# A change to a kernel

A Trainium2 kernel in raw Bass. Each change is traced through the code before it is run; then its result is given, and at the end why.

## The inputs

From the reference program:

~~~python
D_MODEL = 2048
BATCH = 1
SEQ = 512
DEPTH = 1
CTX_LEN = 256
GRID_W = 64
N_DIR = 2
D_MIX = D_MODEL
SSD_WIDTH = D_MIX // 2
GDN_WIDTH = D_MIX - SSD_WIDTH
SSD_HEAD_DIM = 64
SSD_HEADS = SSD_WIDTH // SSD_HEAD_DIM
SSD_GROUPS = 2
SSD_HEADS_PER_GROUP = SSD_HEADS // SSD_GROUPS
SSD_STATE = 128
SSD_CONV_DIM = SSD_WIDTH + 2 * SSD_GROUPS * SSD_STATE
GDN_HEAD_DIM = 128
GDN_HEADS = GDN_WIDTH // GDN_HEAD_DIM
GDN_CONV_DIM = 3 * GDN_WIDTH
CONV_K = 5
CHUNK = 128
EPS = 1e-6
OFF_XBC = D_MIX
OFF_DT = OFF_XBC + SSD_CONV_DIM
OFF_QKV = OFF_DT + N_DIR * SSD_HEADS
OFF_BETA = OFF_QKV + GDN_CONV_DIM
OFF_ALPHA = OFF_BETA + N_DIR * GDN_HEADS
IN_DIM = OFF_ALPHA + N_DIR * GDN_HEADS
DEPTH_2 = 2
N_MEM = 256
W_MEM = D_MODEL // 4
W_CONV = (D_MODEL - W_MEM) // 2
W_DIFF = D_MODEL - W_MEM - W_CONV
W_MIX = W_CONV + W_DIFF + W_MEM
CONV_GROUP_DIM = 128
CONV_GROUPS = W_CONV // CONV_GROUP_DIM
CONV_WIDTH = 3
DIFF_V_DIM = 128
DIFF_HALF_DIM = 64
MEM_HEAD_DIM = 128
def setup_inputs(seed=0):
    out = dict(first_inputs(seed))
    for name, value in second_inputs(seed + 1).items():
        if name != "x":
            out[name + "_2"] = value
    return out
def setup_inputs(seed=0):
    import zlib
    import numpy as np
    out = dict(_drawn_inputs(seed))
    spreads = {}
    factors = {'c_ctx': 3.634,
     'b_ada': 3.205,
     'conv_ssd_b': 5.177,
     'ssd_d': 3.224,
     'ssd_norm_w': 2.763,
     'gdn_norm_w': 4.775,
     'conv_b_2': 6.095,
     'diff_q_norm_g_2': 7.679,
     'diff_k_norm_g_2': 8.0,
     'lambda_k2_2': 5.373,
     'diff_head_norm_g_2': 7.5,
     'mem_norm_g_2': 8.0,
     'mem_q_norm_g_2': 8.0,
     'mem_k_norm_g_2': 8.0}
    for name, (base, spread) in spreads.items():
        noise = np.random.default_rng([zlib.crc32(name.encode()), seed]).standard_normal(out[name].shape)
        drawn = base * np.exp(spread * noise) if base else spread * noise
        out[name] = jnp.asarray(drawn.astype(out[name].dtype))
    for name, factor in factors.items():
        out[name] = (out[name] * factor).astype(out[name].dtype)
    return out
~~~

## The kernel

This version passes the check below. Parts that the changes do not touch are left out, as marked.

~~~python
import numpy as np
import concourse.bass as bass
from concourse import mybir
from contextlib import ExitStack
F32 = mybir.dt.float32
F32R = mybir.dt.float32r
BF16 = mybir.dt.bfloat16
ACT = mybir.ActivationFunctionType
ALU = mybir.AluOpType
AX = mybir.AxisListType
P = 128
D = 2048
KT = D // P
LAT, CTX = 512, 256
TOK = LAT + CTX
EPS = 1e-6
# ... lines 17 to 35 left out
DH, MH = W_DIFF // P, W_MEM // P
# ... lines 37 to 106 left out
def modulate(nc, dr, cols, ident, x_sb, rs):
# ... lines 108 to 112 left out
    with Phase(nc, "ada") as ph:
        st = Stream(ph, banks=False, uk=KT // 4, deep=4, slots=4)
# ... lines 115 to 126 left out
        squared, var_ready, root_ready, diag_ready, rs_done = (ph.sem(n) for n in ("squared", "var_ready", "root_ready", "diag_ready", "rs_done"))
        c_loaded, rows_loaded, x_loaded = ph.sem("c_loaded"), ph.sem("rows_loaded"), [ph.sem(f"x_loaded{j}") for j in range(2)]
# ... lines 129 to 153 left out
        with nc.Block() as block:
# ... lines 155 to 164 left out
            def _(pool):
                def load(n):
                    src, t = tiles[n]
                    pool.dma_start(xin[:, n % 2, :], src[0, t * P:(t + 1) * P, :]).then_inc(x_loaded[n % 2], 16)
# ... lines 169 to 180 left out
                for n in range(2, len(tiles)):
                    pool.wait_ge(x_turned, 4 * (n - 1))
                    pool.wait_ge(squared, n - 1)
# ... lines 184 to 191 left out
            def _(pe):
# ... lines 193 to 195 left out
                def turn_rows(b, s):
                    pe.wait_ge(row_ready, b + 1)
                    pe.sem_inc(passed, 1)
# ... lines 199 to 201 left out
                def body(b0, j, n, dst):
                    pe.wait_ge(x_loaded[j], (n - j) * 8 + 16)
# ... lines 204 to 209 left out
                    for q in range(BT):
# ... lines 211 to 213 left out
                        for u in range(st.U):
# ... lines 215 to 220 left out
                            mm.then_inc(st.unit_done, 1)
# ... lines 222 to 236 left out
            def _(act):
# ... lines 238 to 243 left out
                def body(b0, j, n, dst):
                    for q in range(BT):
                        first = q == 0 and type(b0) is int and b0 == 0
                        st.split_hi(act, b0 + q, (b0 + (q + 1)) * 16, first=first)
                        if q == 0:
# ... lines 249 to 252 left out
                            act.activation(square[:], xin[:, j, :], ACT.Square, accum_out=root[:, bass.ds(n, 1)]).then_inc(squared, 1)
# ... lines 254 to 257 left out
            def _(dve):
# ... lines 259 to 270 left out
                def take(b, s):
                    dve.wait_ge(st.unit_done, b * st.U + st.U)
# ... lines 273 to 287 left out
                dve.wait_ge(squared, NTL)
                dve.tensor_scalar(root[:], root[:], 1.0 / D, EPS, ALU.mult, ALU.add).then_inc(var_ready, 1)
# ... lines 290 to 306 left out
class Stream:
    def __init__(self, ph, ctx=True, banks=True, uk=KT // 2, deep=2, slots=2):
# ... lines 309 to 314 left out
        self.unit_done, self.bank_free = ph.sem("unit_done"), ph.sem("bank_free")
        self.lat = [[ph.pb(f"lat{s}{m}") for m in range(2)] for s in range(2)] if banks else None
        self.ctx = [ph.pb(f"ctx{s}") for s in range(2)] if banks and ctx else None
    def load(self, sp, b, pieces, first=False):
# ... lines 319 to 325 left out
    def split_hi(self, act, b, loaded, n=256, first=False, pieces=1, units=None):
        for j in units or range(self.U):
            act.wait_ge(self.w_loaded[j % self.deep], loaded + j // self.deep * (16 * pieces))
            if not first or j >= self.slots:
                act.wait_ge(self.unit_done, b * self.U + (j - self.slots + 1))
# ... lines 331 to 336 left out
    def products(self, pe, b, s, u_hi, u_lo, tiles=2, lat=True, ctx=True, u_ready=None):
        pe.wait_ge(self.bank_free, b + 1)
        for j in range(self.U):
# ... lines 340 to 353 left out
            mm.then_inc(self.unit_done, 1)
class Norm:
    def __init__(self, ph, src, T, outs, x, cols, modulated=False, rs=None):
# ... lines 357 to 360 left out
            self.sq, self.ones, self.rs = ph.sb("sq", [P, 2, T]), ph.sb("ones", [P, P]), ph.sb("rs", [P, T])
        self.sc = ph.sb("sc", [P, sum(len(segs) for _, _, segs in outs), KT])
        self.banks = [(0, LAT if T > LAT else T)] + ([(LAT, CTX)] if T > LAT else [])
        self.pss = None if self.given else [ph.pb(f"pss{i}") for i in range(len(self.banks))]
        self.ones_loaded, self.x_loaded = ph.sem("ones_loaded"), [ph.sem(f"x_loaded{g}") for g in range(4)]
        self.sq_ready, self.sq_used, self.var_ready = ph.sem("sq_ready"), ph.sem("sq_used"), ph.sem("var_ready")
        self.root_ready, self.scaled, self.moved = ph.sem("root_ready"), ph.sem("scaled"), ph.sem("moved")
        self.round_ready, self.scale_ready, self.u_ready = ph.sem("round_ready"), ph.sem("scale_ready"), ph.sem("u_ready")
    def load(self, sp, dr):
        if not self.given:
            sp.dma_start(self.ones[:], dr.consts[:, C_ONES:C_ONES + P]).then_inc(self.ones_loaded, 16)
        for g in range(4 if self.src is not None else 0):
            x_v = self.src.rearrange("(k p) t -> p k t", p=P)
            sp.dma_start(self.x[:, 4 * g:4 * g + 4, :], x_v[:, 4 * g:4 * g + 4, 0:self.T]).then_inc(self.x_loaded[g], 16)
    def on_act(self, act):
        for k in range(0 if self.given else KT):
            if self.src is not None and k % 4 == 0:
                act.wait_ge(self.x_loaded[k // 4], 16)
            if k >= 2:
                act.wait_ge(self.sq_used, k - 1)
            act.activation(self.sq[:, k % 2, :], self.x[:, k, :], ACT.Square).then_inc(self.sq_ready, 1)
# ... lines 382 to 385 left out
        for k in range(KT):
            act.wait_ge(self.scaled, k + 1)
            n = 0
            for i, (u_hi, _, segs) in enumerate(self.outs):
# ... lines 390 to 396 left out
                if segs[0][3] is not None:
                    op.then_inc(self.moved, 1)
                    act.wait_ge(self.moved, k + 1)
# ... lines 400 to 410 left out
    def on_dve(self, dve):
# ... lines 412 to 443 left out
        for k in range(KT):
            if self.given and self.src is not None and k % 4 == 0:
                dve.wait_ge(self.x_loaded[k // 4], 16)
# ... lines 447 to 450 left out
def project(nc, dr, cols, x_sb, rs):
# ... lines 452 to 459 left out
    with Phase(nc, "proj") as ph:
        u_hi, u_lo = ph.sb("u_hi", [P, KT, TOK], F32R), ph.sb("u_lo", [P, KT, TOK], F32R)
        st = Stream(ph, uk=KT // 4)
# ... lines 463 to 473 left out
        with nc.Block() as block:
# ... lines 475 to 483 left out
            def _(pool):
# ... lines 485 to 487 left out
                for n, (nb, _, ctx, _, _, _, out) in enumerate(SEGS):
                    T = TOK if ctx else LAT
                    with pool.Fori(0, nb) as i:
                        for m in range(2):
                            pool.wait_ge(out_ready[m], i + (BASE[n] + 1 - m))
                            pool.dma_start(out[bass.ds(i * 256 + m * P, P), :], obuf[:, m, 0:T]).then_inc(stored[m], 16)
# ... lines 494 to 504 left out
            def _(act):
# ... lines 506 to 508 left out
                def epilogue(n, i, c, following=True):
# ... lines 510 to 514 left out
                    act.wait_ge(st.unit_done, b * st.U + st.U)
                    for m in range(2):
                        if wcol is None:
                            act.activation(obuf[:, m, 0:LAT], st.lat[s][m][:], ACT.Silu).then_inc(out_ready[m], 1)
# ... lines 519 to 539 left out
                act.wait_ge(st.unit_done, st.U)
# ... lines 541 to 554 left out
            def _(dve):
                def taps(n, i, c):
                    nb, _, ctx, wcol, step, bcol, _ = SEGS[n]
                    if wcol is None:
                        dve.wait_ge(out_ready[1], i * 2 + (BASE[n] + c))
                        dve.sem_inc(st.bank_free, 1)
# ... lines 561 to 579 left out
                    dve.drain().then_inc(st.bank_free, 1)
                dve.sem_inc(st.bank_free, 2)
# ... lines 582 to 586 left out
                dve.sem_inc(st.bank_free, 1)
# ... lines 588 to 602 left out
def decays(nc, dr, tq, ident):
    with Phase(nc, "dec") as ph:
# ... lines 605 to 619 left out
        with nc.Block() as block:
# ... lines 621 to 633 left out
            def _(dve):
# ... lines 635 to 637 left out
                dve.tensor_scalar(xs[:], raw[:], bias[:, 0:1], None, ALU.add).then_inc(d_done, 1)
# ... lines 639 to 720 left out
def ssd(nc, dr, cols, tq, ident):
    XT, NT = SSD_W // P, XBC // P
    GW = SSD_W // SSD_G
    HG = SSD_H // SSD_G
    with Phase(nc, "ssd") as ph:
# ... lines 726 to 737 left out
        zT, sq = ph.sb("zT", [P, XT, LAT]), ph.sb("sq", [P, 2, LAT])
# ... lines 739 to 747 left out
        e_ready, m_ready, diag_done, y_ready = ph.sem("e_ready"), ph.sem("m_ready"), ph.sem("diag_done"), ph.sem("y_ready")
        out_turned, gated, squared, summed = ph.sem("out_turned"), ph.sem("gated"), ph.sem("squared"), ph.sem("summed")
# ... lines 750 to 756 left out
        with nc.Block() as block:
# ... lines 758 to 779 left out
            def _(pool):
# ... lines 781 to 787 left out
                for t, d, g in steps:
# ... lines 789 to 797 left out
                    if c < LCH:
# ... lines 799 to 801 left out
                        pool.tensor_tensor(at, at, tmp[:, ny % 2, :], ALU.add).then_inc(y_added, 1)
# ... lines 803 to 810 left out
            def sum_squares(pe, k):
                pe.wait_ge(squared, k + 1)
                g, n = k // 4, k % 4
                pe.matmul(pb[g][:], ones[:], sq[:, k % 2, :], start=(n == 0), stop=(n == 3)).then_inc(summed, 1)
            @block.tensor
            def _(pe):
# ... lines 817 to 848 left out
                for g in range(SSD_G):
                    with pe.Fori(0, HG // 2) as i:
                        for j in range(2):
                            n = i * 2 + (g * HG + j)
                            pe.wait_ge(m_ready, n + (EB + 1))
                            pe.wait_ge(y_ready, n + 1)
# ... lines 855 to 860 left out
                pe.wait_ge(y_ready, SSD_H + 2)
# ... lines 862 to 871 left out
            def _(act):
# ... lines 873 to 892 left out
                for k in range(XT):
                    act.wait_ge(gated, k + 1)
                    if k >= 2:
                        act.wait_ge(summed, k - 1)
                    act.activation(sq[:, k % 2, :], zT[:, k, :], ACT.Square).then_inc(squared, 1)
# ... lines 898 to 900 left out
            def _(dve):
                dve.sem_inc(m_ready, EB)
# ... lines 903 to 909 left out
                for t, d, g in steps:
# ... lines 911 to 920 left out
                    if t < NCH - 1:
# ... lines 922 to 925 left out
                        else:
# ... lines 927 to 929 left out
                            dve.tensor_tensor(hs, hs, tb[2 + ns % 2][:], ALU.add).then_inc(h_ready, 1)
                        ns += 1
                dve.sem_inc(y_ready, 2)
                dve.wait_ge(cb_taken, 2)
                dve.wait_ge(y_added, len(lat_steps))
                def add_head(i, j, g, n):
                    dve.wait_ge(diag_done, n + 1)
                    at = y[:, :, bass.ds(i * EB * SSD_P + (g * HG + j) * SSD_P, SSD_P)]
                    dve.tensor_tensor(at, at, pb[2 + j % 2][:, 0:LCH * SSD_P].rearrange("p (c e) -> p c e", c=LCH), ALU.add)\
                        .then_inc(y_ready, 1)
                for g in range(SSD_G):
                    with dve.Fori(0, HG // EB) as i:
                        for j in range(EB):
                            n = i * EB + (g * HG + j)
                            dve.wait_ge(e_ready, n + 1)
                            dve.wait_ge(y_ready, n + 1)
# ... lines 946 to 958 left out
                dve.wait_ge(summed, XT)
# ... lines 960 to 968 left out
def gdn(nc, dr, cols, tq, ident):
# ... lines 970 to 972 left out
    with Phase(nc, "gdn") as ph:
        qT, kT, vT = ph.sb("qT", [P, HG, LAT]), ph.sb("kT", [P, HG, TOK]), ph.sb("vT", [P, HG, TOK])
        zT = ph.sb("zT", [P, HG, LAT])
        sq = ph.sb("sq", [P, 2, TOK])
# ... lines 977 to 996 left out
        squared, summed, logged, inverted, unit = (ph.sem(n) for n in ("squared", "summed", "logged", "inverted", "unit"))
# ... lines 998 to 1021 left out
        with nc.Block() as block:
            @block.sync
            def _(sp):
# ... lines 1025 to 1030 left out
                def load(i):
                    for dst, src, sem in ((qT, dr.qT, q_loaded), (kT, dr.kvT, k_loaded)):
                        sp.dma_start(dst[:], src[bass.ds(i * GW, GW), :].rearrange("(k p) t -> p k t", p=P)).then_inc(sem, 16)
                    for d in range(2):
                        sp.dma_start(E[:, d].rearrange("p h c q -> p (h c q)"),
                                     dr.arow[bass.ds(i * HG + (ALPHA0 + d * GDN_H), HG), :].rearrange("a t -> (a t)").partition_broadcast(P))\
                            .then_inc(e_loaded[d], 16)
                    sp.dma_start(vT[:], dr.kvT[bass.ds(i * GW + GDN_W, GW), :].rearrange("(k p) t -> p k t", p=P)).then_inc(v_loaded, 16)
                def load_gate(i):
                    sp.dma_start(zT[:], dr.zT[bass.ds(i * GW + SSD_W, GW), :].rearrange("(k p) t -> p k t", p=P)).then_inc(z_loaded, 16)
                def store(i):
                    for h in range(HG):
                        sp.wait_ge(out_ready, i * HG + (h + 1))
                        sp.dma_start(dr.yT[bass.ds(i * GW + (SSD_W + h * P), P), :], zT[:, h, :]).then_inc(stored, 16)
# ... lines 1045 to 1055 left out
            def _(pool):
                pool.wait_ge(c_loaded, 64)
                pool.tensor_copy(idb[:], bc(ident[:], HG, 1)).then_inc(idb_ready, 1)
                with pool.Fori(0, GDN_H // HG) as i:
                    pool.wait_ge(taken_d, i * (NG // 2) + NG // 2)
                    pool.wait_ge(taken_a, i * (NG // 2) + NG // 2)
                    for t in range(NCH):
# ... lines 1063 to 1071 left out
                        for d in range(2):
# ... lines 1073 to 1079 left out
                            pool.tensor_tensor(tt, tt, bc(ident[:], HG, 1), ALU.add)\
# ... lines 1081 to 1089 left out
            def _(pe):
                pe.wait_ge(c_loaded, 64)
                pe.wait_ge(idb_ready, 1)
                with pe.Fori(0, GDN_H // HG) as i:
                    def w(sem, per, n):
                        pe.wait_ge(sem, i * per + n)
                    for n in range(NT):
                        w(squared, NT, n + 1)
# ... lines 1098 to 1100 left out
                        mm = pe.matmul(Pm[n % 2][:], ones[:], sq[:, n % 2, 0:LAT], start=True, stop=True)
                        if wd > LAT:
                            mm = pe.matmul(Tp[n % 2][:, 0:CTX], ones[:], sq[:, n % 2, LAT:TOK], start=True, stop=True)
                        mm.then_inc(summed, 1)
# ... lines 1105 to 1154 left out
                    def scan(t, part):
                        for d in range(2):
                            c = SCAN[d][t]
                            at, lat = slice(c * P, (c + 1) * P), c < LCH
# ... lines 1159 to 1163 left out
                            if part == 2 and lat:
                                w(r_ready[d], NCH, t + 1)
                                heads_product(X[d], lambda h: qT[:, h, at], S[:, d, :], qs_done[d])
                            if part == 3:
                                w(r_ready[d], NCH, t + 1)
                                w(tt_ready[d], NCH * LV, (t + 1) * LV)
                                if lat:
                                    w(oq_done[d], LCH, lat_before[t] + 1)
                                heads_product(X[d], lambda h: TT[:, d, t % 2, h * P:(h + 1) * P], r[:, d, :], y_done[d])
                            if part == 4 and t < NCH - 1:
                                w(vp_ready[d], NCH - 1, t + 1)
                                if lat:
                                    w(vn_ready[d], LCH, lat_before[t] + 1)
                                heads_product(X[d], lambda h: k_tok[:, c, h * P:(h + 1) * P], vp[:, d, :], ds_done[d])
                            if part == 5 and lat:
# ... lines 1179 to 1202 left out
            def _(act):
                act.wait_ge(eps_ready, 1)
                with act.Fori(0, GDN_H // HG) as i:
                    act.wait_ge(q_loaded, i * 16 + 16)
                    def log_of(n):
                        act.wait_ge(summed, i * NT + (n + 1))
# ... lines 1209 to 1213 left out
                    for n in range(NT):
# ... lines 1215 to 1217 left out
                        if n >= 2:
                            act.wait_ge(summed, i * NT + (n - 1))
                        act.activation(sq[:, n % 2, 0:wd], x[:, h, :], ACT.Square).then_inc(squared, 1)
# ... lines 1221 to 1239 left out
                    act.activation(kq[:], o[:], ACT.Square).then_inc(osq_ready, 1)
# ... lines 1241 to 1243 left out
            def _(dve):
                dve.memset(eps[:, 0:1], EPS * P)
                dve.memset(eps[:, 1:2], EPS)
                dve.drain().then_inc(eps_ready, 1)
                dve.wait_ge(c_loaded, 64)
                with dve.Fori(0, GDN_H // HG) as i:
                    def w(sem, per, n):
                        dve.wait_ge(sem, i * per + n)
                    def col(q, c, d, h, first, n=1):
                        return tq[:, q, c, bass.ds(i * HG + (first + d * GDN_H + h), n)]
                    for d in range(2):
                        w(e_loaded[d], 16, 16)
                        for h in range(HG):
                            for c in range(NCH):
                                op = dve.scalar_tensor_tensor(out=E[:, d, h, c, :], in0=E[:, d, h, c, :], scalar=col(Q_NA, c, d, h, ALPHA0),
                                                              in1=neg[:, d, :], op0=ALU.add, op1=ALU.add)
# ... lines 1260 to 1268 left out
                    def scan(t, part):
                        for d in range(2):
                            c = SCAN[d][t]
                            lat = c < LCH
                            tiles = [(h, slice(h * P, (h + 1) * P)) for h in range(HG)]
                            if part == 1:
                                if t:
                                    w(ks_done[d], NCH - 1, t)
                                    for h, at in tiles:
                                        op = dve.scalar_tensor_tensor(out=r[:, d, at], in0=X[d][:, at], scalar=col(Q_NEA, c, d, h, ALPHA0),
                                                                      in1=v_tok[:, c, at], op0=ALU.mult, op1=ALU.add)
# ... lines 1280 to 1282 left out
                            if part == 2 and lat:
# ... lines 1284 to 1287 left out
                                for h, at in tiles:
                                    op = dve.scalar_tensor_tensor(out=o[:, c, at], in0=X[d][:, at], scalar=col(Q_EA, c, d, h, ALPHA0),
                                                                  in1=o[:, c, at], op0=ALU.mult, op1=ALU.add)
                                op.then_inc(oq_done[d], 1)
                            if part == 3:
# ... lines 1293 to 1296 left out
                                if lat:
                                    dve.tensor_tensor(per_head(vn[:, d, :]), per_head(X[d][:]),
                                                      bc(col(Q_BETA, c, d, 0, BETA0, HG), P, 2), ALU.mult).then_inc(vn_ready[d], 1)
                            if part == 4 and t < NCH - 1:
# ... lines 1301 to 1303 left out
                                else:
                                    for h, at in tiles:
                                        op = dve.scalar_tensor_tensor(out=S[:, d, at], in0=S[:, d, at], scalar=col(Q_ETOT, c, d, h, ALPHA0),
                                                                      in1=X[d][:, at], op0=ALU.mult, op1=ALU.add)
                                op.then_inc(s_ready[d], 1)
                            if part == 5 and lat:
                                dve.drain()
                                w(av_done[d], LCH, lat_before[t] + 1)
                                dve.tensor_tensor(o[:, c, :], o[:, c, :], X[d][:], ALU.add).then_inc(o_done[d], 1)
# ... lines 1313 to 1341 left out
                    dve.tensor_reduce(var[:], kq[:].rearrange("p c (h e) -> p (c h) e", h=HG), AX.X, ALU.add)
                    dve.drain()
                    dve.tensor_scalar(var[:], var[:], 1.0 / P, EPS, ALU.mult, ALU.add).then_inc(var_ready, 1)
# ... lines 1345 to 1357 left out
def project_plain(nc, dr, name, src, T, parts, pairs, cols, x=None, rs=None):
    with Phase(nc, name) as ph:
        st = Stream(ph, ctx=T < LAT)
        u = [(ph.sb(f"u_hi{n}", [P, KT, T], F32R), ph.sb(f"u_lo{n}", [P, KT, T], F32R)) for n in range(len(parts))]
        norm = Norm(ph, src, T, [(hi, lo, [(0, T, scale, None)]) for (hi, lo), (_, scale, _) in zip(u, parts)],
                    ph.sb("x", [P, KT, T]) if x is None else x, cols, rs=rs)
# ... lines 1364 to 1368 left out
        def bank(s, m):
            return st.lat[s][m][:] if T == LAT else st.ctx[s][:, m * CTX:(m + 1) * CTX]
        with nc.Block() as block:
            @block.sync
            def _(sp):
                norm.load(sp, dr)
                for n, (part, turns, ca, cb, _, _) in enumerate(pairs):
# ... lines 1376 to 1379 left out
                    with sp.Fori(1 if n == 0 else 0, turns) as i:
                        for c, col in enumerate((ca, cb)):
                            st.load(sp, i * 2 + (BASE[n] + c), [(0, w_v[:, :, bass.ds(i * 256 + col, 256)])])
            @block.gpsimd
            def _(pool):
                for n, (part, turns, ca, cb, _, _) in enumerate(pairs):
                    out = parts[part][2]
                    with pool.Fori(0, turns) as i:
                        for c, col in enumerate((ca, cb)):
                            pool.wait_ge(out_ready, i * 4 + (2 * BASE[n] + 2 * c + 2))
                            pool.dma_start(out[bass.ds(i * 256 + col, 256), :].rearrange("(m p) t -> p m t", p=P),
# ... lines 1391 to 1394 left out
            def _(pe):
                norm.on_pe(pe)
                for c in range(2):
                    st.products(pe, c, c, *u[0], lat=T == LAT, ctx=T < LAT, u_ready=None if c else norm.u_ready)
                for n, (part, turns, *_) in enumerate(pairs):
                    with pe.Fori(0 if n else 1, turns) as i:
                        for c in range(2):
                            st.products(pe, i * 2 + (BASE[n] + c), c, *u[part], lat=T == LAT, ctx=T < LAT)
            @block.scalar
            def _(act):
                def epilogue(n, i, c):
                    func = pairs[n][4 + c]
                    act.wait_ge(st.unit_done, i * 4 + (2 * BASE[n] + 2 * c + 2))
# ... lines 1408 to 1419 left out
                        i = pairs[n][1] - 1
                        st.split_hi(act, i * 2 + BASE[n] + 1, i * 32 + 16 * (BASE[n] + 2))
                        epilogue(n, i, 0)
                        epilogue(n, i, 1)
            @block.vector
            def _(dve):
                def free(n, i, c):
                    dve.wait_ge(out_ready, i * 4 + (2 * BASE[n] + 2 * c + 2))
                    dve.sem_inc(st.bank_free, 1)
                dve.sem_inc(st.bank_free, 2)
                st.split_lo(dve, 0)
                norm.on_dve(dve)
                for n in range(len(pairs)):
                    last = n == len(pairs) - 1
                    with dve.Fori(0, pairs[n][1] - last) as i:
                        for c in range(2):
                            st.split_lo(dve, i * 2 + (BASE[n] + c + 1))
                            free(n, i, c)
                    if last:
                        i = pairs[n][1] - 1
                        st.split_lo(dve, i * 2 + BASE[n] + 1)
                        free(n, i, 0)
def project_out(nc, dr, name, w_v, src_x, dst_x, cols, post, x, x_rs):
    NB = D // 256
# ... lines 1444 to 1449 stand in the diff
        pss = ph.pb("pss")
        y_loaded, x_loaded, c_loaded = [ph.sem(f"y_loaded{g}") for g in range(4)], ph.sem("x_loaded"), ph.sem("c_loaded")
        y_hi_ready, y_ready, zero_ready = ph.sem("y_hi_ready"), ph.sem("y_ready"), ph.sem("zero_ready")
        moved, squared, summed = ph.sem("moved"), ph.sem("squared"), ph.sem("summed")
        var_ready, std_ready, rs_ready, scaled = ph.sem("var_ready"), ph.sem("std_ready"), ph.sem("rs_ready"), ph.sem("scaled")
        added, stored = ph.sem("added"), ph.sem("stored")
        x_squared, x_summed, x_var_ready, x_root_ready = (ph.sem(n) for n in ("x_squared", "x_summed", "x_var_ready", "x_root_ready"))
        px = ph.pb("px")
        y_v, x_v = (a.rearrange("(k p) t -> p k t", p=P) for a in (dr.yT, src_x))
        with nc.Block() as block:
            @block.sync
            def _(sp):
                st.load(sp, 0, [(0, w_v[:, :, 0:256])], first=True)
# ... lines 1463 to 1472 stand in the diff
                for g in range(4):
                    sp.wait_ge(added, 4 * g + 4)
                    sp.dma_start(o_v[:, 4 * g:4 * g + 4, :], x[:, 4 * g:4 * g + 4, :]).then_inc(stored, 16)
                sp.wait_ge(stored, 64)
            @block.gpsimd
            def _(pool):
                if post:
                    pool.wait_ge(rs_ready, 1)
                    for k in range(0, KT, 2):
                        pool.tensor_tensor(res[:, k, :], res[:, k, :], rs[:], ALU.mult).then_inc(scaled, 1)
# ... lines 1483 to 1489 stand in the diff
                def add_squares(i):
                    for n in range(4):
                        pe.wait_ge(squared, i * 4 + (n + 1))
# ... lines 1493 to 1520 stand in the diff
                        act.wait_ge(y_loaded[k // 4], 16)
                    act.activation(y_hi[:, k, :], x[:, k, :], ACT.Copy).then_inc(y_hi_ready, 1)
                with act.Fori(0, NB // 2 - 1) as i:
                    for c in range(2):
                        st.split_hi(act, i * 2 + (c + 1), i * 32 + 16 * (c + 2))
                        epilogue(i, c)
                i = NB // 2 - 1
                st.split_hi(act, i * 2 + 1, i * 32 + 32)
                epilogue(i, 0)
                epilogue(i, 1)
# ... lines 1531 to 1556 stand in the diff
                        free(i, c)
# ... lines 1558 to 1564 stand in the diff
                    dve.wait_ge(moved, KT)
                    dve.wait_ge(summed, KT + 2)
                    dve.tensor_scalar(rs[:], pss[:], 1.0 / D, EPS, ALU.mult, ALU.add).then_inc(var_ready, 1)
                    dve.wait_ge(std_ready, 1)
                    dve.reciprocal(rs[:], rs[:]).then_inc(rs_ready, 1)
                    dve.drain()
                    for k in range(KT):
                        if k % 2 == 0:
                            dve.tensor_tensor(res[:, k + 1, :], res[:, k + 1, :], rs[:], ALU.mult)
                            dve.wait_ge(scaled, k // 2 + 1)
                        else:
                            dve.drain()
# ... lines 1577 to 1588 stand in the diff
    with Phase(nc, "fin") as ph:
        o = ph.sb("o", [P, LCH, D])
        bank = [ph.pb(f"bank{i}") for i in range(4)]
        turned, taken_d, taken_a, stored = (ph.sem(n) for n in ("turned", "taken_d", "taken_a", "stored"))
        order = [(g, t) for g in range(4) for t in range(LCH)]
        with nc.Block() as block:
            @block.sync
            def _(sp):
                for g in range(4):
                    sp.wait_ge(taken_d, 2 * g + 2)
                    sp.wait_ge(taken_a, 2 * g + 2)
                    sp.dma_start(dr.out[0].rearrange("(t p) n -> p t n", p=P)[:, :, g * 512:(g + 1) * 512],
                                 o[:, :, g * 512:(g + 1) * 512]).then_inc(stored, 16)
                sp.wait_ge(stored, 64)
            @block.tensor
            def _(pe):
                for q, (g, t) in enumerate(order):
                    if q >= 4:
                        pe.wait_ge(taken_a if q % 2 else taken_d, (q - 4) // 2 + 1)
                    for k in range(4):
                        mm = pe.transpose(bank[q % 4][:, k * P:(k + 1) * P], x[:, 4 * g + k, t * P:(t + 1) * P], ident[:])
                    mm.then_inc(turned, 1)
            @block.vector
            def _(dve):
# ... lines 1613 to 1622 left out
def mix(nc, dr, l, cols, ident):
# ... lines 1624 to 1631 left out
    with Phase(nc, f"mix{l}") as ph:
# ... lines 1633 to 1635 left out
        sq = ph.sb("sq", [P, 2, LAT])
# ... lines 1637 to 1644 left out
        sums, rc = ph.sb("sums", [P, 8 * (DH + MH)]), ph.sb("rc", [P, 8])
# ... lines 1646 to 1658 left out
        eps_ready, summed, logged, inverted = (ph.sem(n) for n in ("eps_ready", "summed", "logged", "inverted"))
        squared = [ph.sem(f"squared{j}") for j in range(2)]
# ... lines 1661 to 1685 left out
        with nc.Block() as block:
            @block.sync
            def _(sp):
# ... lines 1689 to 1706 left out
                with sp.Fori(1, DH // 2) as i:
                    for j in range(2):
                        sp.wait_ge(qk_ready, i * 2 + j)
                        sp.dma_start(alibi[:, j, :], dr.alibi[:, bass.ds(i * (2 * ABIAS) + j * ABIAS, ABIAS)]).then_inc(alibi_loaded[j], 16)
# ... lines 1711 to 1718 left out
            def _(pool):
                for n in range(0, NN, 2):
# ... lines 1721 to 1725 left out
                    if n:
                        pool.wait_ge(summed, n - 1)
                    pool.tensor_tensor(sq[:, 0, 0:wd], x, x, ALU.mult).then_inc(squared[0], 1)
# ... lines 1729 to 1741 left out
            def _(pe):
                pe.sem_inc(pv_done, 2)
                pe.wait_ge(c_loaded, 16 * 6)
                for n in range(NN):
                    _, wd, mat, _ = norm_tile(n)
                    pe.wait_ge(squared[n % 2], n // 2 + 1)
                    if n >= 2:
                        pe.wait_ge(logged, n - 1)
                    pe.matmul(nb[n % 2][:, 0:wd], mat[:], sq[:, n % 2, 0:wd], start=True, stop=True).then_inc(summed, 1)
# ... lines 1751 to 1768 left out
                def weigh(i, s):
# ... lines 1770 to 1778 left out
                    def times_v(b):
                        u = 4 * s + b
                        pe.wait_ge(pt_ready[b % 2], i * 8 + (u // 2 + 2))
                        for k in range(LCH):
                            mm = pe.matmul(ob[c][:, b * P:(b + 1) * P], PT[:, b % 2, k, :],
                                           v_tok[:, k, bass.ds(i * 2 * P + j * P, P)], start=(k == 0), stop=(k == LCH - 1))
# ... lines 1785 to 1804 left out
                pe.sem_inc(mtr, 2)
# ... lines 1806 to 1814 left out
                def mem_weigh(i, j, following):
# ... lines 1816 to 1826 left out
                    for g in range(2):
                        pe.wait_ge(mpt, i * 4 + (2 * j + g + 3))
                        for b in range(2):
                            for k in range(MT):
                                mm = pe.matmul(ob[0][:, (2 * g + b) * P:(2 * g + b + 1) * P], PT[:, g, b * MT + k, :],
                                               mv_tok[:, k, bass.ds(i * 2 * P + j * P, P)], start=(k == 0), stop=(k == MT - 1))
# ... lines 1833 to 1849 left out
            def _(act):
                act.wait_ge(eps_ready, 1)
                def log_of(n):
                    _, wd, _, (scale, e) = norm_tile(n)
                    act.wait_ge(summed, n + 1)
                    act.activation(inv[:, n, 0:wd], nb[n % 2][:, 0:wd], ACT.Ln, bias=eps[:, e:e + 1], scale=scale).then_inc(logged, 1)
                for n in range(1, NN, 2):
# ... lines 1857 to 1861 left out
                    if n >= 2:
                        act.wait_ge(summed, n - 1)
                    act.activation(sq[:, 1, 0:wd], x, ACT.Square).then_inc(squared[1], 1)
# ... lines 1865 to 1878 left out
                def exps(i, s, blocks):
# ... lines 1880 to 1882 left out
                    for b in blocks:
                        act.activation(sc[:, 4 * c + b, :], sc[:, 4 * c + b, :], ACT.Exp, bias=nmx[:, 4 * c + b:4 * c + b + 1],
                                       accum_out=sums[:, bass.ds(i * 16 + (4 * s + b), 1)]).then_inc(exp_done, 1)
# ... lines 1886 to 1895 left out
                act.sem_inc(pt_ready[0], 1)
# ... lines 1897 to 1903 left out
                act.sem_inc(mexp, 2)
                act.wait_ge(var_ready, 1)
                act.activation(var[:], var[:], ACT.Sqrt).then_inc(std_ready, 1)
                with act.Fori(0, MH // 2) as i:
                    for j in range(2):
                        for g in range(2):
                            act.wait_ge(mtr, i * 4 + (2 * j + g + 1))
                            act.wait_ge(mmax, i * 4 + (2 * j + g + 1))
                            for b in range(2):
                                op = act.activation(sc[:, 2 * g + b, 0:MEMTOK], sb[g][:, b * MEMTOK:(b + 1) * MEMTOK], ACT.Exp,
                                                    bias=nmx[:, 2 * g + b:2 * g + b + 1],
                                                    accum_out=sums[:, bass.ds(i * 8 + (8 * DH + 4 * j + 2 * g + b), 1)])
                            op.then_inc(mexp, 1)
            @block.vector
            def _(dve):
                for e, v in enumerate((DIFF_HALF * EPS, EPS, P * EPS)):
# ... lines 1920 to 1925 left out
                dve.tensor_reduce(lam[:, 0:2], lamp[:], AX.X, ALU.add).then_inc(lam_sum, 1)
                h0 = COL["diff_head_norm_g_2"] + l
                dve.tensor_scalar(gain[:], cols[:, h0:h0 + 1], 1.0 - lam_init, None, ALU.mult)
                for k in range(CT):
# ... lines 1930 to 1938 left out
                    dve.tensor_scalar(cz[:, j, :], cv[:, j, 0, :], cols[:, w0 + CT:w0 + CT + 1], cols[:, b0:b0 + 1], ALU.mult, ALU.add)
                    for wc, (a, z, off) in ((w0, (1, LAT, -1)), (w0 + 2 * CT, (0, LAT - 1, 1))):
                        dve.drain()
                        dve.scalar_tensor_tensor(out=cz[:, j, a:z], in0=cv[:, j, 0, a + off:z + off], scalar=cols[:, wc:wc + 1],
                                                 in1=cz[:, j, a:z], op0=ALU.mult, op1=ALU.add)
# ... lines 1944 to 1952 left out
                dve.tensor_scalar(lam[:, 2:3], lam[:, 2:3], -lam_init, None, ALU.add)
# ... lines 1954 to 1959 left out
                def head(i, j):
                    unit(dyn(qk, bass.ds(i * 2 + j, 1)), qs[:, j, :], COL["diff_q_norm_g_2"] + l, dyn(inv, bass.ds(i * 2 + j, 1)))
                    unit(dyn(qk, bass.ds(i * 2 + (DH + j), 1)), ks[:, j, :], COL["diff_k_norm_g_2"] + l,
                         dyn(inv, bass.ds(i * 2 + (DH + j), 1)))
                def maxima(i, s, first=False):
# ... lines 1965 to 1972 left out
                    for b in range(LCH):
                        dve.wait_ge(score_done, i * 16 + (4 * s + b + 1))
                        dve.sem_inc(passed, 1)
                        dve.tensor_tensor_reduce(out=sc[:, 4 * c + b, :], in0=sb[b % 2][:],
                                                 in1=alibi[:, j, (LCH - 1 - b) * P:(LCH - 1 - b) * P + LAT],
                                                 scale=1.0, scalar=-3.0e38, op0=ALU.add, op1=ALU.max,
# ... lines 1979 to 1989 left out
                def combine(i, j):
                    dve.wait_ge(exp_done, i * 16 + (8 * j + 8))
                    dve.reciprocal(rc[:], sums[:, bass.ds(i * 16 + 8 * j, 8)])
# ... lines 1993 to 1996 left out
                    at = dyn(o, bass.ds(i * 2 + j, 1))
# ... lines 1998 to 2000 left out
                    dve.tensor_tensor(at, at, otmp[:], ALU.add).then_inc(comb_done, 1)
                for sem in (read_done, pt_ready[1], comb_done, mcomb):
                    dve.sem_inc(sem, 1)
# ... lines 2004 to 2020 left out
                dve.sem_inc(mpt, 2)
                def mem_units(i, j):
                    unit(dyn(mq, bass.ds(i * 2 + j, 1)), qs[:, j, :], COL["mem_q_norm_g_2"] + l, dyn(inv, bass.ds(i * 2 + (NQK + j), 1)))
                    unit(dyn(mk, bass.ds(i * 2 + j, 1), MEMTOK), ks[:, j, :], COL["mem_k_norm_g_2"] + l,
                         dyn(inv, bass.ds(i * 2 + (NQK + MH + j), 1), MEMTOK), MEMTOK)
# ... lines 2026 to 2032 left out
                def mem_head(i, j, following):
# ... lines 2034 to 2041 left out
                    dve.reciprocal(rc[:, 0:4], sums[:, bass.ds(i * 8 + (8 * DH + 4 * j), 4)])
                    dve.drain()
                    dve.wait_ge(mpv, i * 4 + (2 * j + 2))
                    at = dyn(o, bass.ds(i * 2 + (DH + j), 1))
# ... lines 2046 to 2052 left out
                dve.tensor_scalar(var[:], var[:], 1.0 / P, EPS, ALU.mult, ALU.add).then_inc(var_ready, 1)
# ... lines 2054 to 2077 left out
def program(nc, dr):
    with Phase(nc, "all") as whole:
# ... lines 2080 to 2097 left out
        for l in range(LAYERS + 1):
            with Phase(nc, f"x{l}") as ph:
                x, x_rs = ph.sb("x", [P, KT, LAT]), ph.sb("x_rs", [P, LAT])
# ... lines 2101 to 2135 left out
~~~

## The check

Each version is built for the chip and then run in the instruction-level simulator with its race detector on. The run must end, and the outputs must be finite and agree with the reference within bounds. A version can fail by a data race, a semaphore race, a deadlock, NaN or inf, wrong values, a read of memory that it has not written, or a refusal by the build. The simulator fills memory that was never written with NaN and refuses most reads of bytes that still belong to an earlier tile. The race detector takes semaphore waits and drains, with what follows from them, as order. Queue order serves between TensorE's matmuls and transposes, except in the row-tile case below; on another engine it does not order a compute instruction's write after an earlier compute instruction's read, whatever the distance. It also counts as data races, when nothing orders them, two engines on one PSUM bank and 32-partition quadrant, reads included; two matmuls from different row tiles of one tiling mode into one bank and quadrant; and two Pool instructions in which different Q7 cores both read or both write the same 16 partitions, the cores being counted from each operand's start partition. A wait on an engine's compute instruction covers its earlier compute instructions. Most reads of SBUF or PSUM bytes last written under another tensor's name are refused, padding included.

## Change 1, to the kernel above

~~~diff
--- before.py
+++ after.py
@@ -1444,6 +1444,7 @@
     with Phase(nc, name) as ph:
         st = Stream(ph, ctx=False)
         y_hi, y_lo = ph.sb("y_hi", [P, KT, LAT], F32R), ph.sb("y_lo", [P, KT, LAT], F32R)
+        sums = post or dst_x is not None
         res = ph.sb("res", [P, KT, LAT])
         sq = ph.sb("sq", [P, 2, LAT])
         rs, ones, gate = ph.sb("rs", [P, LAT]), ph.sb("ones", [P, P]), ph.sb("gate", [P, KT])
@@ -1463,10 +1464,13 @@
                 sp.dma_start(ones[:], dr.consts[:, C_ONES:C_ONES + P]).then_inc(c_loaded, 16)
                 for g in range(4):
                     sp.dma_start(x[:, 4 * g:4 * g + 4, :], y_v[:, 4 * g:4 * g + 4, :]).then_inc(y_loaded[g], 16)
+                if not post:
+                    sp.dma_start(res[:], x_v[:, :, 0:LAT]).then_inc(x_loaded, 16)
                 with sp.Fori(1, NB) as i:
                     st.load(sp, i, [(0, w_v[:, :, bass.ds(i * 256, 256)])])
-                sp.wait_ge(y_ready, KT)
-                sp.dma_start(x[:], x_v[:, :, 0:LAT]).then_inc(x_loaded, 16)
+                if post:
+                    sp.wait_ge(y_ready, KT)
+                    sp.dma_start(x[:], x_v[:, :, 0:LAT]).then_inc(x_loaded, 16)
                 if dst_x is None:
                     return
                 o_v = dst_x.rearrange("(k p) t -> p k t", p=P)
@@ -1483,7 +1487,7 @@
             @block.tensor
             def _(pe):
                 pe.wait_ge(c_loaded, 16)
-                if post:
+                if sums:
                     pe.sem_inc(summed, 2)
                     pe.wait_ge(zero_ready, 1)
                     pe.matmul(pss[:], ones[:], rs[:], start=True, stop=False, skip_group_check=True)
@@ -1493,28 +1497,35 @@
                         pe.matmul(pss[:], ones[:], sq[:, n % 2, :], start=False, stop=False, skip_group_check=True).then_inc(summed, 1)
                 for c in range(2):
                     st.products(pe, c, c, y_hi, y_lo, ctx=False, u_ready=None if c else y_ready)
-                if post:
+                if sums:
                     add_squares(0)
                 with pe.Fori(1, NB // 2) as i:
                     for c in range(2):
                         st.products(pe, i * 2 + c, c, y_hi, y_lo, ctx=False)
-                    if post:
+                    if sums:
                         add_squares(i)
-                if dst_x is not None:
+                if post:
                     for k in range(KT):
                         pe.wait_ge(x_squared, k + 1)
                         pe.matmul(px[:], ones[:], sq[:, k % 2, :], start=(k == 0), stop=(k == KT - 1)).then_inc(x_summed, 1)
             @block.scalar
             def _(act):
                 def epilogue(i, c):
+                    if not post:
+                        if sums:
+                            for m in range(2):
+                                act.wait_ge(summed, i * 4 + (2 * c + m + 1))
+                                act.wait_ge(added, i * 4 + (2 * c + m + 1))
+                                at = x[:, bass.ds(i * 4 + (2 * c + m), 1), :].rearrange("p a t -> p (a t)")
+                                act.activation(sq[:, m, :], at, ACT.Square).then_inc(squared, 1)
+                        return
                     act.wait_ge(st.unit_done, i * 4 + (2 * c + 2))
                     for m in range(2):
                         at = res[:, bass.ds(i * 4 + (2 * c + m), 1), :].rearrange("p a t -> p (a t)")
                         act.activation(at, st.lat[c][m][:], ACT.Copy).then_inc(moved, 1)
-                    if post:
-                        for m in range(2):
-                            act.wait_ge(summed, i * 4 + (2 * c + m + 1))
-                            act.activation(sq[:, m, :], st.lat[c][m][:], ACT.Square).then_inc(squared, 1)
+                    for m in range(2):
+                        act.wait_ge(summed, i * 4 + (2 * c + m + 1))
+                        act.activation(sq[:, m, :], st.lat[c][m][:], ACT.Square).then_inc(squared, 1)
                 st.split_hi(act, 0, 16, first=True)
                 for k in range(KT):
                     if k % 4 == 0:
@@ -1531,26 +1542,36 @@
                 if post:
                     act.wait_ge(var_ready, 1)
                     act.activation(rs[:], rs[:], ACT.Sqrt).then_inc(std_ready, 1)
-                if dst_x is not None:
+                if post:
                     for k in range(KT):
                         act.wait_ge(added, k + 1)
                         if k >= 2:
                             act.wait_ge(x_summed, k - 1)
                         act.activation(sq[:, k % 2, :], x[:, k, :], ACT.Square).then_inc(x_squared, 1)
+                if dst_x is not None:
                     act.wait_ge(x_var_ready, 1)
                     act.activation(x_rs[:], x_rs[:], ACT.Sqrt).then_inc(x_root_ready, 1)
             @block.vector
             def _(dve):
                 def free(i, c):
-                    dve.wait_ge(squared if post else moved, i * 4 + (2 * c + 2))
-                    dve.sem_inc(st.bank_free, 1)
+                    if post:
+                        dve.wait_ge(squared, i * 4 + (2 * c + 2))
+                        dve.sem_inc(st.bank_free, 1)
+                        return
+                    dve.wait_ge(st.unit_done, i * 4 + (2 * c + 2))
+                    for m in range(2):
+                        at = bass.ds(i * 4 + (2 * c + m), 1)
+                        dve.tensor_tensor(x[:, at, :].rearrange("p a t -> p (a t)"), st.lat[c][m][:],
+                                          res[:, at, :].rearrange("p a t -> p (a t)"), ALU.add).then_inc(added, 1)
+                    dve.drain().then_inc(st.bank_free, 1)
                 dve.sem_inc(st.bank_free, 2)
-                if post:
+                if sums:
                     dve.memset(rs[:], 0.0).then_inc(zero_ready, 1)
                 st.split_lo(dve, 0)
                 for k in range(KT):
                     dve.wait_ge(y_hi_ready, k + 1)
                     dve.tensor_tensor(y_lo[:, k, :], x[:, k, :], y_hi[:, k, :].bitcast(F32), ALU.subtract).then_inc(y_ready, 1)
+                dve.wait_ge(x_loaded, 16)
                 with dve.Fori(0, NB // 2 - 1) as i:
                     for c in range(2):
                         st.split_lo(dve, i * 2 + (c + 1))
@@ -1558,7 +1579,6 @@
                 i = NB // 2 - 1
                 st.split_lo(dve, i * 2 + 1)
                 free(i, 0)
-                dve.wait_ge(x_loaded, 16)
                 if post:
                     g0 = COL["mod"] + 2 * KT
                     dve.tensor_tensor(gate[:], cols[:, g0:g0 + KT], cols[:, COL["post_norm_w"]:COL["post_norm_w"] + KT], ALU.mult)
@@ -1577,12 +1597,13 @@
                         dve.scalar_tensor_tensor(out=x[:, k, :], in0=res[:, k, :], scalar=gate[:, k:k + 1], in1=x[:, k, :],
                                                  op0=ALU.mult, op1=ALU.add).then_inc(added, 1)
                 else:
-                    dve.wait_ge(moved, KT)
-                    for k in range(KT):
-                        dve.tensor_tensor(x[:, k, :], x[:, k, :], res[:, k, :], ALU.add).then_inc(added, 1)
+                    free(i, 1)
                 if dst_x is not None:
-                    dve.wait_ge(x_summed, KT)
-                    dve.tensor_scalar(x_rs[:], px[:], 1.0 / D, EPS, ALU.mult, ALU.add).then_inc(x_var_ready, 1)
+                    if post:
+                        dve.wait_ge(x_summed, KT)
+                    else:
+                        dve.wait_ge(summed, KT + 2)
+                    dve.tensor_scalar(x_rs[:], (px if post else pss)[:], 1.0 / D, EPS, ALU.mult, ALU.add).then_inc(x_var_ready, 1)
                     dve.wait_ge(x_root_ready, 1)
                     dve.reciprocal(x_rs[:], x_rs[:])
 def finish(nc, dr, x, ident):
~~~

### Trace

1. The hunks in order.
   - 1444: new Python flag `sums`. No buffer changes.
   - 1463, SP: with `post` false, `res` is loaded early from `x_v` (`x_loaded`, 16). With `post` true, the reload of `x` stays after the weight loop and `y_ready`.
   - 1483 and 1493, PE: the `pss` seed and `add_squares` now run under `sums`. The `px` sums run under `post`.
   - ACT `epilogue`: with `post` false it only squares `x` tiles into `sq`, after `summed` and `added`.
   - 1531, ACT tail: the `x_squared` loop is under `post`, the root under `dst_x`.
   - DVE `free`: with `post` false it adds bank and `res` into `x`, then drains into `bank_free`. The `rs` memset is under `sums`.
   - DVE: `dve.wait_ge(x_loaded, 16)` goes from after `free(i, 0)` to before the `Fori`.
   - DVE tail: `free(i, 1)` replaces the add loop, and `x_rs` comes from `pss` or `px`.

2. Constants. `NB = D // 256 = 8`. `Stream(ph, ctx=False)` takes the defaults `uk=KT // 2 = 8`, `deep=2`, `slots=2`. The loop bound `self.U` is then two units per block, which agrees with the epilogue's wait of `i * 4 + (2 * c + 2)`. Eight blocks are 16 units over two load buffers and two split slots. The two `lat` bank sets alternate by block.

3. `post` false, the early load. `res` has no earlier reader or writer, since ACT no longer copies into it. DVE waits `x_loaded` 16 before reading it. The DMA's full count of 16 means all its data has landed, as the Trainium skill's DMA page states. SP issues this load before the weight loop, so the DVE wait depends on nothing later. Closed.

4. `post` false: does `free(0, 0)` overwrite `x[:, 0:2, :]` while y is still being read there?
   - ACT's reads are covered by DVE's wait for `y_hi_ready`, up to 16.
   - DVE's own reads feed `y_ready`. PE takes `u_ready=None if c else y_ready` in block 0, whose last unit needs all 16 k tiles.
   - DVE waits `unit_done` 2 before writing. The waits therefore order the write after the y_lo reads, without leaning on queue order. Closed.

5. `post` false, the engine cycle around squares.
   - First trip: ACT does `split_hi` 1, then needs `added` 1 and 2. DVE does `split_lo(1)`, then `free(0, 0)` on `unit_done` 2, giving `added` 2 and a third `bank_free`.
   - ACT then does `split_hi` 2, whose waits on `unit_done` are 3 and 4, both from block 1. DVE does `split_lo(2)` and `free(0, 1)`, giving `added` 4.
   - PE, after block 1, waits `squared` 1 to 4, which then arrive. It goes on to blocks 2 and 3.
   - Middle trip i=2: `added` reaches 12 and `summed` reaches 14 with its seed of 2.
   - Last trip i=3: `free(3, 0)` and `free(3, 1)` bring `added` to 16. The final `summed` wait is 18 = 16 + 2. Closed.

6. `post` false, `sq` reuse and banks.
   - Square n waits `summed` n + 1. Seeded with 2, that means n - 1 matmuls are done, so square n - 2 has been consumed from the same half.
   - ACT no longer touches `st.lat`. DVE reads it after `unit_done`, and `dve.drain().then_inc(st.bank_free, 1)` frees it after the reads.
   - `tensor_tensor` has one PSUM input and one SBUF input, both fp32, which is legal on VectorE. `x` goes out to DRAM only after `added`.
   - `pss` is seeded by a matmul with start=True on zeroed `rs`, behind `zero_ready`. It is read after `summed` 18. Closed.

7. `post` true: what does the moved `dve.wait_ge(x_loaded, 16)` require? Its only producer is SP's line under `if post:`, which follows `with sp.Fori(1, NB) as i: st.load(...)` and `sp.wait_ge(y_ready, KT)`. `y_ready` 16 is no obstacle, because DVE posts those increments before the moved wait. The weight loop is the question: can SP issue blocks 1 to 7 while DVE stands there?

8. State when DVE reaches the moved wait.
   - DVE has done `sem_inc(st.bank_free, 2)`, `split_lo(0)` and the y_lo loop. `split_lo(1)` and every `free` lie inside or after the `Fori`, behind the wait.
   - `bank_free` is 2. `products` begins with `pe.wait_ge(self.bank_free, b + 1)`. Blocks 0 and 1 need 1 and 2, and block 2 needs 3, which only `free(0, 0)` supplies.
   - So `unit_done` can never pass 4, even if block 1 completes.

9. ACT in the same state.
   - `split_hi(b)` waits `unit_done >= b * 2 + (j - 1)`. For b=2 the values are 3 and 4. For b=3, j=0 needs 5, which is out of reach. No split of block 3 or later can happen.
   - ACT's `epilogue(0, 1)` also supplies nothing to DVE that would pass the `x_loaded` wait.

10. SP in the same state.
   - The body of `Stream.load` is left out, so its exact wait is not quoted. With `deep` 2, however, a load of block b+1 reuses the buffers of block b.
   - Block 1's buffers cannot be released before its low split, which is a DVE instruction behind the wait.
   - Even if release followed the high split alone, blocks from 4 onward would be held, since block 3 is never split. SP must issue block 7 before the x load.
   - A load with no such wait would overwrite unsplit weights, which the passing version cannot be doing.

11. The cycle for `post` true: DVE waits `x_loaded`; SP's x load sits behind weight loads that wait for buffers; those buffers wait for splits and `unit_done`; these wait for `split_lo(1)` and `free(0, 0)` on DVE. Before the change the wait stood after the loop and `free(i, 0)`, where all splits were already done, so SP could finish. No timing opens this cycle.

12. Is `post` true ever run? The calls in `program` are left out. The printed function keeps a full `post` branch with `cols[:, COL["post_norm_w"]:...]` and gate, and the passing code distinguishes both settings. With two kinds of layer, at least one call with each value is the natural reading. The `post` false call alone passes steps 3 to 6.

13. Remaining places for `post` true. ACT squares, `px` sums and the tail keep their counts when `dst_x` is given. No race or refused operand appears in the added code ahead of the stall.

14. Weighing. The `post` false path traces clean; its riskiest access, the in-place write of `x`, is closed by `dve.wait_ge(st.unit_done, ...)` behind `u_ready`. The unconditional hoisted wait closes a cycle through SP's weight loop in the `post` true call, on every schedule. The forecast is that the run stops with DVE at `x_loaded`, SP in the weight loads, and PE and ACT starved.

Verdict before the run: it deadlocks (chance of passing: 5 in 100).

### Result

The version deadlocked.

~~~text
DeadlockException: Deadlock detected!
simulate(): machine quiescent with 48 timeline(s) still parked — deadlock:
  core 0 I-12821: parked on SemWait { wait: SyncWait { sync_type: semaphore, id: 120, ant_name: Some("out0_rs_ready"), wait_mode: sem_ge_imm, wait_value: Some(1), wait_reg: None }, receive_overhead_ns: 35 }
  core 0 I-12952: parked on SemWait { wait: SyncWait { sync_type: semaphore, id: 103, ant_name: Some("out0_lo_ready"), wait_mode: sem_ge_imm, wait_value: Some(3), wait_reg: None }, receive_overhead_ns: 29 }
[cut]
~~~

## Trying a fix

Step 11 found it. In the cut message, Pool waits for `out0_rs_ready` 1, from DVE's `post` tail; `out0_lo_ready` 3 is likely PE missing `split_lo(1)`. The hoisted `x_loaded` wait may precede the loop only when `post` is false; otherwise it belongs before the tail.

~~~diff
--- before.py
+++ after.py
@@ -1572,5 +1572,6 @@
                     dve.wait_ge(y_hi_ready, k + 1)
                     dve.tensor_tensor(y_lo[:, k, :], x[:, k, :], y_hi[:, k, :].bitcast(F32), ALU.subtract).then_inc(y_ready, 1)
-                dve.wait_ge(x_loaded, 16)
+                if not post:
+                    dve.wait_ge(x_loaded, 16)
                 with dve.Fori(0, NB // 2 - 1) as i:
                     for c in range(2):
@@ -1581,4 +1582,5 @@
                 free(i, 0)
                 if post:
+                    dve.wait_ge(x_loaded, 16)
                     g0 = COL["mod"] + 2 * KT
                     dve.tensor_tensor(gate[:], cols[:, g0:g0 + KT], cols[:, COL["post_norm_w"]:COL["post_norm_w"] + KT], ALU.mult)
~~~

With `post` true, DVE again reaches every split and `free` before it waits for the late load, so SP can finish its weight loads. The `post` false call keeps its early wait and the work in `free`. The patch adds no buffer or count. The remaining risk is a fault in the `post` false path that the stall hid; its counts of 16 for `added` and 18 for `summed` agree, so passing is likely. Chance of passing: 88 in 100.

The patched version passed the check.

The patched version passed, so the run confirms that the placement of the `x_loaded` wait caused the stall; it was not run on a chip. The patch cures the fault and gives up no part of the change: the `post` false call keeps its early load of `res` and its adds in `free`. The two hunks were not tested apart. That PE is the engine waiting for `out0_lo_ready` rests on left-out lines.

## Why change 1 failed

The deciding rule comes from the code: no wait may depend on an increment that itself stands behind that wait. Before the change, DVE's wait for `x_loaded` followed the `Fori`, the last `split_lo` and `free(i, 0)`, so SP's weight loop had all that it needed from DVE. A chip would hang too; the Trainium skill's page on debugging hangs names unsatisfiable semaphore waits as a cause.

The trace in hindsight. The forecast was right. Steps 7, 8 and 11 decided it, and they hold. The bound in step 8 is looser than the run: "can never pass 4" holds, but a low split of block 1 that never comes likely keeps `unit_done` at 2, and block 2's high split, which waits for 3, is then already out of reach. Step 10 rested on the left-out body of `Stream.load`; the deadlock supports it. Step 12 guessed that a call with `post` true exists, and the result settles that. The `post` false path, traced clean in steps 3 to 6, agrees with the patched version.

To carry over. When a DMA wait is hoisted ahead of a loop in code shared by both branches, check for each branch where that DMA is issued, and whether the waits ahead of it on its queue need work now behind the hoisted wait.
